# A change to a kernel

A Trainium2 kernel in raw Bass. Each change is traced through the code before it is run; then its result is given, and at the end why.

## The inputs

From the reference program:

~~~python
D_MODEL = 1024
BATCH = 1
SEQ = 256
DEPTH = 1
DEC_BATCH = 1
DEC_SEQ = 64
PAST_LEN = 512
CHUNK = 64
Q_BLOCK = 128
FOX_HD = 64
FOX_HEADS = (D_MODEL // 2) // FOX_HD
FOX_W = FOX_HEADS * FOX_HD
DIFF_HD = 64
DIFF_HEADS = (D_MODEL // 2) // (2 * DIFF_HD)
DIFF_W = DIFF_HEADS * 2 * DIFF_HD
MIX_WIDTH = FOX_W + DIFF_W
OFF_FQ = 0
OFF_FK = OFF_FQ + FOX_W
OFF_FV = OFF_FK + FOX_W
OFF_FF = OFF_FV + FOX_W
OFF_DQ = OFF_FF + FOX_HEADS
OFF_DK = OFF_DQ + DIFF_W
OFF_DV = OFF_DK + DIFF_W
IN_COLS = OFF_DV + DIFF_W
NUM_BUCKETS = 32
MAX_DISTANCE = 128
N_EXPERTS = 32
TOP_K = 4
D_FF = D_MODEL
SWIGLU_LIMIT = 7.0
SWIGLU_ALPHA = 1.702
PLE_DIM = 256
NORM_EPS = 1e-6
SUBLN_EPS = 1e-5
NEG_INF = -1e30
FORGET_BIAS_INIT = 2.0
kernel_name = "fox_diff_hybrid_moe_stream_step"
_drawn_inputs = setup_inputs
def setup_inputs(seed: int = 0) -> dict:
    key = jax.random.key(seed)
    ks = iter(jax.random.split(key, 40))
    f32 = jnp.float32
    def nrm(shape, scale=1.0):
        return jax.random.normal(next(ks), shape, f32) * scale
    inp = {}
    inp["x_prompt"] = nrm((BATCH, SEQ, D_MODEL))
    inp["x_sample"] = nrm((DEC_BATCH, DEC_SEQ, D_MODEL))
    inp["p_prompt"] = nrm((DEPTH, BATCH, SEQ, PLE_DIM))
    inp["p_sample"] = nrm((DEPTH, DEC_BATCH, DEC_SEQ, PLE_DIM))
    inp["cache_fox_k"] = nrm((DEPTH, DEC_BATCH, PAST_LEN, FOX_HEADS, FOX_HD))
    inp["cache_fox_v"] = nrm((DEPTH, DEC_BATCH, PAST_LEN, FOX_HEADS, FOX_HD))
    inp["cache_fox_logf"] = jax.nn.log_sigmoid(FORGET_BIAS_INIT + nrm((DEPTH, DEC_BATCH, PAST_LEN, FOX_HEADS)))
    inp["cache_diff_k"] = nrm((DEPTH, DEC_BATCH, PAST_LEN, DIFF_HEADS, 2, DIFF_HD))
    inp["cache_diff_v"] = nrm((DEPTH, DEC_BATCH, PAST_LEN, DIFF_HEADS, 2 * DIFF_HD))
    inp["g_mix"] = 1.0 + nrm((DEPTH, D_MODEL), 0.02)
    inp["w_in"] = nrm((DEPTH, D_MODEL, IN_COLS), D_MODEL ** -0.5)
    inp["b_forget"] = FORGET_BIAS_INIT + nrm((DEPTH, FOX_HEADS), 0.1)
    inp["diff_lambda"] = nrm((DEPTH, 4, DIFF_HD), 0.1)
    inp["diff_subln_g"] = 1.0 + nrm((DEPTH, 2 * DIFF_HD), 0.02)
    inp["rel_bias_table"] = nrm((NUM_BUCKETS, DIFF_HEADS), 0.1)
    inp["w_o"] = nrm((DEPTH, MIX_WIDTH, D_MODEL), MIX_WIDTH ** -0.5)
    inp["g_ffn"] = 1.0 + nrm((DEPTH, D_MODEL), 0.02)
    inp["w_router"] = nrm((DEPTH, D_MODEL, N_EXPERTS), D_MODEL ** -0.5)
    inp["b_router"] = nrm((DEPTH, N_EXPERTS), 0.01)
    inp["w_gate"] = nrm((DEPTH, N_EXPERTS, D_MODEL, D_FF), D_MODEL ** -0.5)
    inp["b_gate"] = nrm((DEPTH, N_EXPERTS, D_FF), 0.01)
    inp["w_up"] = nrm((DEPTH, N_EXPERTS, D_MODEL, D_FF), D_MODEL ** -0.5)
    inp["b_up"] = nrm((DEPTH, N_EXPERTS, D_FF), 0.01)
    inp["w_down"] = nrm((DEPTH, N_EXPERTS, D_FF, D_MODEL), D_FF ** -0.5)
    inp["b_down"] = nrm((DEPTH, N_EXPERTS, D_MODEL), 0.01)
    inp["g_ple"] = 1.0 + nrm((DEPTH, D_MODEL), 0.02)
    inp["w_ple_gate"] = nrm((DEPTH, D_MODEL, D_MODEL), D_MODEL ** -0.5)
    inp["w_ple_proj"] = nrm((DEPTH, PLE_DIM, D_MODEL), PLE_DIM ** -0.5)
    inp["g_final"] = 1.0 + nrm((D_MODEL,), 0.02)
    return inp
def setup_inputs(seed=0):
    import zlib
    import numpy as np
    out = dict(_drawn_inputs(seed))
    spreads = {}
    factors = {'b_gate': 8.0, 'b_up': 8.0, 'b_down': 8.0, 'g_ple': 44.966, 'g_final': 7.454}
    for name, (base, spread) in spreads.items():
        noise = np.random.default_rng([zlib.crc32(name.encode()), seed]).standard_normal(out[name].shape)
        drawn = base * np.exp(spread * noise) if base else spread * noise
        out[name] = jnp.asarray(drawn.astype(out[name].dtype))
    for name, factor in factors.items():
        out[name] = (out[name] * factor).astype(out[name].dtype)
    return out
~~~

## The kernel

This version passes the check below. Parts that the changes do not touch are left out, as marked.

~~~python
from contextlib import ExitStack
import itertools
import math
import numpy as np
import concourse.bass as bass
from concourse import mybir
F32 = mybir.dt.float32
BF16 = mybir.dt.bfloat16
I32 = mybir.dt.int32
U32 = mybir.dt.uint32
ALU = mybir.AluOpType
ACT = mybir.ActivationFunctionType
AXX = mybir.AxisListType.X
P = 128
D = 1024
DC = D // P
SEQ, DEC, PAST = 256, 64, 512
NTOK = SEQ + DEC
ROWS = [128, 128, 64]
COL = [64, 192, 0]
NT = 3
FH, HD = 8, 64
DH = 4
GW = 512
CHUNK = 64
OFF_FF = 3 * GW
NEG = -1e30
SCALE = 1.0 / math.sqrt(HD)
LAMBDA_INIT = 0.8 - 0.6 * math.exp(-0.3 * 0)
EPS, SUB_EPS = 1e-6, 1e-5
NE, TOPK = 32, 4
LIMIT, ALPHA = 7.0, 1.702
NB, MAXD = 32, 128
KEYS = PAST + NTOK
SLOTS = 64
RUNS = NTOK // SLOTS
EXTRA = NTOK * TOPK // (SLOTS + 1) + 1
STATIC = 4
DOUBLES = (6, 18)
ND = len(DOUBLES)
BASE = NE + ND
RIDERS = tuple(d + k + 1 for k, d in enumerate(DOUBLES))
ITEMS = BASE + EXTRA
COLS = ITEMS + 2
FAR = 4096
RING = 8
PPI = 6
GROUP = 4
LAST = (4, 5, 6, 7, 0, 1)
QC = 4
CHUNK_SLOTS = 8
SC = [(0, 128), (128, 384), (384, 960)]
SW = 960
BC = [(512, 640), (384, 640), (0, 576)]
BW = 640
def t5_ranges():
# ... lines 57 to 59 left out
    for rel in rels:
# ... lines 61 to 63 left out
        b = (nb if rel > 0 else 0) + (n if n < me else min(large, nb - 1))
        if out and out[-1][0] == b:
            out[-1][2] = rel
        else:
            out.append([b, rel, rel])
    return out, rels[0]
def build(nc, A, O):
    ctx = ExitStack()
    with ctx:
        def sb(name, shape, dt=F32):
            return ctx.enter_context(nc.sbuf_tensor(name, shape, dt))
        def sem(name):
            return ctx.enter_context(nc.semaphore(name))
        ps = ctx.enter_context(nc.psum_tensor("ps", [P, 8, 512], F32))
        psf = ps[:, :, :].rearrange("p b n -> p (b n)")
        ring = sb("ring", [P, RING, DC * 512])
        X = sb("X", [P, NT, D])
        H = sb("H", [P, NT, D])
        hT = sb("hT", [P, DC, NTOK])
        area = sb("area", [P, 9216])
        def piece4(slot):
            return ring[:, slot, :].rearrange("p (c n) -> p c n", c=QC)
        def piece(slot):
            return ring[:, slot, :].rearrange("p (c n) -> p c n", c=DC)
# ... lines 88 to 99 left out
        S = ring[:, 1, 0:4 * SW].rearrange("p (b n) -> p b n", b=4)
# ... lines 101 to 103 left out
        CT = ring[0:FH, 5, 3072:3072 + KEYS]
        a = 0
        def cut(n):
            nonlocal a
            a += n
            return area[:, a - n:a]
# ... lines 110 to 124 left out
        L = cut(NT * NE).rearrange("p (t n) -> p t n", t=NT)
# ... lines 126 to 147 left out
        prow = area[:, 9216 - NT * 256:9216].rearrange("p (t n) -> p t n", t=NT)
        assert a <= 9216 - NT * 256 and all(d % GROUP == GROUP - 2 for d in DOUBLES)
        ident = sb("ident", [P, P])
        below = sb("below", [P, P])
# ... lines 152 to 160 left out
        LF = sb("LF", [P, NT, FH])
        LC = sb("LC", [P, 4, FH])
# ... lines 163 to 203 left out
        yscr = nc.dram_tensor("expert_rows", [NTOK * TOPK * 2, GW], F32, kind="Internal").ap()
        cscr = nc.dram_tensor("running_logs", [FH, KEYS], F32, kind="Internal").ap()
        rvec = nc.dram_tensor("rel_vector", [DH, 768], F32, kind="Internal").ap()
        rscr = nc.dram_tensor("rel_by_distance", [DH, P, 769], F32, kind="Internal").ap()
# ... lines 208 to 217 left out
        hT_ps, hT_sb = sem("hT_ps"), sem("hT_sb")
        kc_ps, kc_sb = sem("kc_ps"), sem("kc_sb")
        ff_ps, zabs, lse, lf_ok = sem("ff_ps"), sem("zabs"), sem("lse"), sem("lf_ok")
        ct_ps, ct_sb = sem("ct_ps"), sem("ct_sb")
        u_ps, u_sb = sem("u_ps"), sem("u_sb")
        kr_ps, kr_sb = sem("kr_ps"), sem("kr_sb")
        s_ps, s_sb, exp_ok, prob_ok = sem("s_ps"), sem("s_sb"), sem("exp_ok"), sem("prob_ok")
        pt_ps, pt_sb, o_ps, o_sb = sem("pt_ps"), sem("pt_sb"), sem("o_ps"), sem("o_sb")
        sub_ss, sub_rstd, mixed_ok = sem("sub_ss"), sem("sub_rstd"), sem("mixed_ok")
        wo_ps, x1_ok = sem("wo_ps"), sem("x1_ok")
        hn_ps, hn_sb = sem("hn_ps"), sem("hn_sb")
        lg_ps, mask_ok, pos_ps, need_ps, top_ok, w_exp = sem("lg_ps"), sem("mask_ok"), sem("pos_ps"), sem("need_ps"), sem("top_ok"), sem("w_exp")
        y_out = sem("y_out")
        items_ok, scatter_turn = sem("items_ok"), sem("scatter_turn")
        wst = [sem(f"wst{i}") for i in range(RING)]
        piece_used = sem("piece_used")
        pick_ok, sel_ok, rows_ps, num_ps, rows_sb, rownum_ok = [sem(n) for n in ("pick_ok", "sel_ok", "rows_ps", "num_ps", "rows_sb", "rownum_ok")]
        tokT_ps, tok_ok, actT_ps, actT_ok = [sem(n) for n in ("tokT_ps", "tok_ok", "actT_ps", "actT_ok")]
        g_sb, sig_ok, up_sb, act_ok = sem("g_sb"), sem("sig_ok"), sem("up_sb"), sem("act_ok")
        lane_ps, tally_ps = sem("lane_ps"), sem("tally_ps")
        zero_ok, zero_out = sem("zero_ok"), sem("zero_out")
        pickw_ok, pickT_ps, pickT_sb, ret_ps = sem("pickw_ok"), sem("pickT_ps"), sem("pickT_sb"), sem("ret_ps")
        y_sb, rowi_ok, y_dma, yrow_free = sem("y_sb"), sem("rowi_ok"), sem("y_dma"), sem("yrow_free")
        pair_ok, need_ok, rank_ps, table_ps = sem("pair_ok"), sem("need_ok"), sem("rank_ps"), sem("table_ps")
        tail_in = [sem(f"tail_in{i}") for i in range(4)]
        yg = [[sem(f"yg{i}_{k}") for k in range(TOPK)] for i in range(NT)]
        x2_ok, pT_ps, pT_sb, pj_ps, pj_sb, gt_ps, tg_ok, x3_ok = [sem(n) for n in ("x2_ok", "pT_ps", "pT_sb", "pj_ps", "pj_sb", "gt_ps", "tg_ok", "x3_ok")]
        block = ctx.enter_context(nc.Block())
        OFF_D = OFF_FF + FH
        OFF = {(1, "q"): OFF_D, (1, "k"): OFF_D + GW, (1, "v"): OFF_D + 2 * GW, (0, "q"): 0, (0, "k"): GW, (0, "v"): 2 * GW}
        PRODUCTS = [(1, "q", 0), (1, "k", 0),
                    (1, "q", 1), (1, "k", 1), (1, "v", 0), (1, "v", 1), (1, "v", 2),
                    (1, "q", 2), (1, "k", 2),
                    (1, "q", 3), (1, "k", 3), (0, "v", 0),
                    (0, "q", 0), (0, "k", 0), (0, "v", 1),
                    (0, "v", 2), (0, "q", 1), (0, "k", 1),
                    (0, "q", 2), (0, "k", 2),
                    (0, "q", 3), (0, "k", 3)]
        BEFORE, EARLY = 2, 7
        FILL = [5, 2, 3, 3, 3, 2, 2, 0, 0]
        FILLED = [BEFORE + sum(FILL[:p]) for p in range(len(FILL) + 1)]
        assert FILLED[-1] == len(PRODUCTS)
        CHUNKS = [i for i, (x, kind, m) in enumerate(PRODUCTS) if kind != "v"]
        def product_bank(i):
            return (4, 7, 4, 7, 5, 6, 4)[i] if i < EARLY else 7
        def bank_before(i):
            return max([k for k in range(i) if product_bank(k) == product_bank(i)], default=None)
        def chunk(k):
            o = (k % CHUNK_SLOTS) * DC * P
            return chunks[:, o:o + DC * P].rearrange("p (c n) -> p c n", c=DC)
        def out_bank(i):
            return 6 + (i % 2 if i >= 8 else 0)
        def score_bank(u):
            return 2 * (u % 2)
        OUT_PRE = 10 * 16
        w_in = A["w_in"][0].rearrange("(c p) n -> p c n", p=P)
        w_o = A["w_o"][0].rearrange("(c p) n -> p c n", p=P)
        wexp = [A[n][0].rearrange("e (h p c) n -> e h p c n", h=2, c=QC) for n in ("w_gate", "w_up", "w_down")]
        UNITS = [(1, u // 2, u % 2) for u in range(8)] + [(0, h // 2, h % 2) for h in range(8)]
        OUTS = [(2 * i, 2 * i + 1) for i in range(DH)] + [(8 + h,) for h in range(FH)]
        OUT_OF = {u: i for i, us in enumerate(OUTS) for u in us}
        NU, NO = len(UNITS), len(OUTS)
        PAIRS = NU // 2
        def outs_of(p):
            return [i for i, us in enumerate(OUTS) if 0 <= p < PAIRS and us[0] // 2 == p]
        def lin(i, m, a=0):
            reg, c, step = i
            return c * m + a if reg is None else reg * (step * m) + (c * m + a)
        def item(i, d=0):
            return (i[0], i[1] + d, i[2])
        def at(c):
            return (None, c, 1)
        def slot_of(q):
            return q % RING
        def gate_bank(t):
            return (0, 2, 6)[t]
        def ple_bank(t):
            return (3, 6, 3)[t]
        FIRST = at(0)
        G_BANK, U_BANK, Y_BANK, ROWS_BANK, TOK_BANK, ACT_BANK, TAB_BANK, NUM_BANK = range(8)
        POS_BANKS, COUNT_BANK = (5, 5, 3), 4
        def down(tile, n):
            return tile[n * SLOTS:(n + 1) * SLOTS, :]
        @block.sync
        def _(sp):
            sp.dma_start(X[:, 0:2, :], A["x_prompt"][0].rearrange("(t p) n -> p t n", p=P)).then_inc(x_in, 16)
            sp.dma_start(X[0:DEC, 2, :], A["x_sample"][0]).then_inc(x_in, 16)
            for x, n in enumerate(("cache_fox_k", "cache_diff_k")):
                sp.dma_start(kcache[x], A[n].rearrange(RE[n], p=P)).then_inc(kc_in[x], 16)
            sp.dma_start(wff[:, :, :], w_in[:, :, OFF_FF:OFF_FF + FH]).then_inc(ff_in, 16)
            sp.dma_start(LC[:, :, :], A["cache_fox_logf"][0, 0].rearrange("(t p) h -> p t h", p=P)).then_inc(ff_in, 16)
            def load_chunk(k):
                x, kind, m = PRODUCTS[CHUNKS[k]]
                o = OFF[x, kind] + m * P
                sp.dma_start(chunk(k), w_in[:, :, o:o + P]).then_inc(wqk[k % CHUNK_SLOTS], 16)
            def load_values(x):
                sp.dma_start(wv, w_in[:, :, OFF[x, "v"]:OFF[x, "v"] + GW]).then_inc(wv_in, 16)
            for k in range(4):
                load_chunk(k)
            load_values(1)
            for k in range(4, CHUNK_SLOTS):
                load_chunk(k)
            for x, n in enumerate(("cache_fox_v", "cache_diff_v")):
                sp.dma_start(vcache[x], A[n].rearrange(RE[n], p=P)).then_inc(vc_in, 16)
            def load(e, s, slot):
                src = wexp[s // 2][bass.ds(e, 1), s % 2].rearrange("a p c n -> (a p) c n") if not isinstance(e, int) else wexp[s // 2][e, s % 2]
                sp.dma_start(piece4(slot), src).then_inc(wst[slot], 16)
            def load_logs(h):
                if h >= 2:
                    sp.wait_ge(s_sb, 2 * DH + h - 1)
                sp.dma_start(logs[:, h % 2, :], cscr[h:h + 1, :].to_broadcast([P, KEYS])).then_inc(logs_in[h % 2], 16)
            sp.wait_ge(ct_sb, 1)
            sp.dma_start(cscr[:, :], CT).then_inc(logs_out, 16)
            sp.wait_ge(logs_out, 16)
            load_logs(0)
            load_logs(1)
            sp.wait_ge(zero_ok, 1)
            sp.dma_start(yscr.rearrange("(p r) n -> p r n", p=P), zrow.unsqueeze(1).to_broadcast([P, NTOK * TOPK * 2 // P, GW])).then_inc(zero_out, 16)
            sp.wait_ge(u_ps, EARLY)
            load_values(0)
            for k in range(CHUNK_SLOTS, len(CHUNKS)):
                sp.wait_ge(u_ps, CHUNKS[k - CHUNK_SLOTS] + 1)
                load_chunk(k)
            for h in range(2, FH):
                load_logs(h)
            sp.wait_ge(u_ps, len(PRODUCTS))
            for h in range(2):
# ... lines 345 to 366 left out
            def loaded(i):
                return sp.value_load(loadtab[0:1, bass.ds(lin(i, 1), 1)], min_val=0, max_val=NE - 1)
            def load_all(ld):
                e = loaded(ld)
                for s in range(PPI):
                    sp.wait_ge(piece_used, lin(ld, PPI, s + 1 - RING))
                    load(e, s, slot_of(ld[1] * PPI + s))
# ... lines 374 to 384 left out
            def rows_back(t):
                r = ROWS[t]
                src = yscr[2 * t * P * TOPK:2 * (t * P + r) * TOPK, :].rearrange("(p k h) n -> p k (h n)", k=TOPK, h=2)
                sp.wait_ge(piece_used, nl * PPI + (t + 1))
                for k in range(TOPK):
                    sp.dma_start(Yg[t][0:r, k, :], src[:, k, :]).then_inc(yg[t][k], 16)
# ... lines 391 to 408 left out
            def link(ins):
                nonlocal n
                n += 1
                ins.then_inc(pool_seq, 1)
                pool.wait_ge(pool_seq, n)
            def tri(tile, base, width, op, fill):
                return g.affine_select(out=tile, in_=tile, compare_op=op, fill=fill, base=base,
                                       pattern=[[1, width]], channel_multiplier=-1)
# ... lines 417 to 427 left out
            def power(tile, width, scale, eps, src_sem, src_n, dst_sem):
                pool.wait_ge(src_sem, src_n)
                link(g.tensor_scalar(tile, tile, scale, eps, ALU.mult, ALU.add))
                g.tensor_tensor(tile, tile, half[0:tile.shape[0], 0:width], ALU.pow).then_inc(dst_sem, 1)
            def norm_power(k, t):
                power(ss[0:ROWS[t], k, t:t + 1], 1, 1.0 / D, EPS, sumsq, NT * k + t + 1, rstd_ok)
# ... lines 434 to 500 left out
        def _(act_e):
            s = nc.scalar
            n = 0
            def link(ins):
                nonlocal n
                n += 1
                ins.then_inc(act_seq, 1)
                act_e.wait_ge(act_seq, n)
# ... lines 509 to 512 left out
            def squares(k, t):
                r = ROWS[t]
                out = H[0:r, t, :] if k < 2 else Yg[t][0:r, k - 2, :]
                s.activation(out, X[0:r, t, :], ACT.Square, accum_out=ss[0:r, k, t:t + 1]).then_inc(sumsq, 1)
            def evac_T(k, gi):
                for j, c in enumerate((4, 5, 6, 7, 0, 1, 2, 3)):
                    act_e.wait_ge(hT_ps, DC * k + j + 1)
                    s.activation(hT[:, c, :], ps[:, c, 0:NTOK], ACT.Copy, scale=gT[:, 8 * gi + c:8 * gi + c + 1]).then_inc(hT_sb, 1)
            act_e.wait_ge(x_in, 32)
            for t in range(NT):
                squares(0, t)
            s.dma_start(bf[:, :], A["b_forget"].to_broadcast([P, FH])).then_inc(small_in, 16)
            s.dma_start(dlam, A["diff_lambda"].rearrange("a b c -> a (b c)").to_broadcast([P, 4 * HD])).then_inc(small_in, 16)
            s.dma_start(subg[:, :], A["diff_subln_g"].to_broadcast([P, P])).then_inc(small_in, 16)
            s.dma_start(br[:, :], A["b_router"].to_broadcast([P, NE])).then_inc(small_in, 16)
            s.dma_start(gE[:, :, :], A["g_ffn"][0].rearrange("(h p c) -> p h c", h=2, c=QC)).then_inc(small_in, 16)
            s.dma_start(wr[:, :, :], A["w_router"][0].rearrange("(c p) n -> p c n", p=P)).then_inc(small_in, 16)
            act_e.wait_ge(gT_sb, 1)
            evac_T(0, 0)
            act_e.wait_ge(zabs, 1)
            act_e.wait_ge(consts, 2)
            link(s.activation(z[:, 2, :], z[:, 1, :], ACT.Exp, scale=-1.0))
            s.activation(z[:, 3, :], z[:, 2, :], ACT.Ln, bias=ones[:, 0:1]).then_inc(lse, 1)
            def evac_product(i):
                x, kind, m = PRODUCTS[i]
                act_e.wait_ge(u_ps, i + 1)
                b = product_bank(i)
                if kind == "q":
                    ins = s.activation(qT[x][:, m, :], ps[:, b, 0:NTOK], ACT.Copy, scale=SCALE)
                elif kind == "k":
                    ins = s.activation(kT[x][:, m, PAST:KEYS], ps[:, b, 0:NTOK], ACT.Copy)
                elif m < 2:
                    ins = s.activation(vnew[x][:, m, :], ps[:, b, :], ACT.Copy)
                else:
                    for n in range(2):
                        ins = s.activation(vnew[x][0:DEC, m, n * 256:(n + 1) * 256], down(ps[:, b, 0:256], n), ACT.Copy)
                ins.then_inc(u_sb, 1)
            for i in range(BEFORE):
                evac_product(i)
            act_e.wait_ge(zabs, 2)
            s.activation(lam[:, 2:4], lam[:, 0:2], ACT.Exp).then_inc(lse, 1)
            def evac_PT(i):
                act_e.wait_ge(pt_ps, i + 1)
                if i >= 2:
                    act_e.wait_ge(o_ps, i - 1)
                s.activation(PTs[:, i % 2, 0:384], ps[:, 4, 0:384], ACT.Copy)
                s.activation(PTs[:, i % 2, 384:640], ps[:, 5, 0:256], ACT.Copy)
                s.activation(PTs[0:64, i % 2, 640:704], ps[0:64, 5, 256:320], ACT.Copy).then_inc(pt_sb, 1)
            def evac_O(i):
                act_e.wait_ge(o_ps, i + 1)
                w, c0 = (P, GW + i * P) if i < DH else (HD, (i - DH) * HD)
                for t in range(NT):
                    r = ROWS[t]
                    u = OUTS[i][0]
                    last = s.activation(H[0:r, t, c0:c0 + w], ps[0:r, out_bank(i), t * P:t * P + w], ACT.Copy,
                                        scale=ri[0:r, u, t:t + 1])
                last.then_inc(o_sb, 1)
            def exponents(u):
                act_e.wait_ge(s_sb, u + 1)
                for t in range(NT):
                    r = ROWS[t]
                    v = S[0:r, u % 4, SC[t][0]:SC[t][1]]
                    last = s.activation(v, v, ACT.Exp, bias=mx[0:r, u, t:t + 1], accum_out=rs[0:r, u, t:t + 1])
                last.then_inc(exp_ok, 1)
            for p in range(PAIRS + 1):
                fills = iter(range(FILLED[p], FILLED[p + 1]))
                outs = outs_of(p - 1)
                for i in itertools.islice(fills, 1):
                    evac_product(i)
                last = p == PAIRS - 1
                if p < PAIRS and not last:
                    exponents(2 * p)
                if not outs:
                    exponents(1)
                for j, o in enumerate(outs):
                    evac_PT(o)
                    if j == 0 and last:
                        exponents(2 * p)
                    if j == 0 and p < PAIRS:
                        exponents(2 * p + 1)
                    for i in itertools.islice(fills, 1):
                        evac_product(i)
                    evac_O(o)
                for i in fills:
                    evac_product(i)
            for j, c in enumerate((4, 5, 6, 7, 0, 1, 2, 3)):
                act_e.wait_ge(hT_ps, DC + j + 1)
                s.activation(hT[:, c, :], ps[:, c, 0:NTOK], ACT.Copy).then_inc(hT_sb, 1)
            for t in range(NT):
                act_e.wait_ge(x1_ok, 2 * (t + 1))
                squares(1, t)
            for t in range(NT):
                r = ROWS[t]
                act_e.wait_ge(top_ok, t + 1)
                s.activation(w4[0:r, t, :], top[0:r, t, 0:TOPK], ACT.Exp, bias=wsum[0:r, 0, t:t + 1],
                             accum_out=wsum[0:r, 1, t:t + 1]).then_inc(w_exp, 1)
            def token_rows(i):
                act_e.wait_ge(rows_ps, lin(i, 1, 1))
                s.activation(tok_rows, ps[:, ROWS_BANK, :], ACT.Copy).then_inc(rows_sb, 1)
            def gate_sigmoid(i):
                act_e.wait_ge(g_sb, lin(i, 1, 1))
                s.activation(sig, gate, ACT.Sigmoid, scale=ALPHA).then_inc(sig_ok, 1)
            def act_columns(i):
                act_e.wait_ge(actT_ps, lin(i, 1, 1))
                s.activation(actT.rearrange("p c n s -> p (c n s)"), ps[:, ACT_BANK, :], ACT.Copy).then_inc(actT_ok, 1)
            def down_rows(i):
                act_e.wait_ge(yrow_free, lin(i, 1, 1))
                s.activation(yrow, ps[:, Y_BANK, :], ACT.Copy).then_inc(y_sb, 1)
            def trip(i, ld=None):
                gate_sigmoid(i)
                token_rows(item(i, 1))
                act_columns(i)
                act_e.wait_ge(piece_used, lin(ld or i, PPI, 6))
                down_rows(i)
            def double(k):
                a, b = at(RIDERS[k] - 1), at(RIDERS[k])
                token_rows(b)
                gate_sigmoid(a)
                gate_sigmoid(b)
                act_columns(a)
                token_rows(item(b, 1))
                act_e.wait_ge(lane_ps, 3 * k + 3)
                down_rows(a)
                act_columns(b)
                act_e.wait_ge(piece_used, PPI * DOUBLES[k] + 6)
                down_rows(b)
            token_rows(FIRST)
            act_e.wait_ge(pT_ps, 1)
            act_e.wait_ge(tok_ok, 1)
            s.activation(pT[0], ps[:, ACT_BANK, 0:NTOK], ACT.Copy)
            s.activation(pT[1], ps[:, Y_BANK, 0:NTOK], ACT.Copy).then_inc(pT_sb, 1)
            trip(FIRST)
            act_e.wait_ge(items_ok, 1)
            nl = act_e.value_load(cnti[0:1, 0:1], min_val=NE - 1, max_val=NE + EXTRA - 1)
            n1 = nl + ND
            with act_e.Fori(0, DOUBLES[0] - 1) as j:
                trip((j, 1, 1))
            double(0)
            with act_e.Fori(DOUBLES[0], DOUBLES[1] - 1) as j:
                trip((j, 2, 1), (j, 1, 1))
            double(1)
            with act_e.Fori(DOUBLES[1], nl - 1) as j:
                trip((j, 3, 1), (j, 1, 1))
            def side_rows(t):
                act_e.wait_ge(pj_ps, t + 1)
                if t < 2:
                    ins = s.activation(ple[:, t, :], psf[:, ple_bank(t) * 512:(ple_bank(t) + 2) * 512], ACT.Copy)
                else:
                    for h in range(2):
                        ins = s.activation(ple[0:DEC, t, h * GW:(h + 1) * GW], down(ps[:, ple_bank(t), :], h), ACT.Copy)
                ins.then_inc(pj_sb, 1)
# ... lines 664 to 673 left out
            def evac_tile(t):
                r = ROWS[t]
                act_e.wait_ge(hT_ps, 2 * DC + t + 1)
                for c in range(DC):
                    ins = s.activation(hT[:, c, COL[t]:COL[t] + r], ps[:, 4 + c // 4, (c % 4) * P:(c % 4) * P + r],
                                       ACT.Copy, scale=gT[:, 16 + c:17 + c])
                ins.then_inc(hT_sb, 1)
# ... lines 681 to 684 left out
            for t in range(NT):
                r = ROWS[t]
                for h in range(2):
# ... lines 688 to 691 left out
                    s.activation(tsig[0:r, h * GW:(h + 1) * GW], src, ACT.Sigmoid, scale=ss[0:r, 2, t:t + 1] if t < 2 else 1.0).then_inc(tg_ok, 1)
                    if h == 0 and t + 1 < NT:
                        evac_tile(t + 1)
                act_e.wait_ge(x3_ok, t + 1)
                squares(3, t)
        @block.tensor
        def _(pe):
            T = nc.tensor
            def mm(out, lhsT, rhs, first, last):
                return T.matmul(out, lhsT, rhs, start=first, stop=last)
# ... lines 702 to 704 left out
            def rows_to_T(k, order, guard):
                for c in order:
                    guard(c)
                    for t in range(NT):
                        r = ROWS[t]
                        last = T.transpose(ps[:, c, COL[t]:COL[t] + r], H[0:r, t, c * P:(c + 1) * P], ident[0:r, 0:r])
                    last.then_inc(hT_ps, 1)
            def cached_keys(x, guard):
                pe.wait_ge(kc_in[x], 16)
                for m in range(4):
                    guard(m)
                    for t in range(4):
                        last = T.transpose(ps[:, 4 * x + m, t * P:(t + 1) * P], kcache[x][:, t, m * P:(m + 1) * P], ident[:, :])
                    last.then_inc(kc_ps, 1)
# ... lines 719 to 749 left out
            def project(i):
                x, kind, m = PRODUCTS[i]
                b = product_bank(i)
                if kind == "v":
                    pe.wait_ge(wv_in, 16 * (2 - x))
                else:
                    k = CHUNKS.index(i)
                    pe.wait_ge(wqk[k % CHUNK_SLOTS], 16 * (k // CHUNK_SLOTS + 1))
                if bank_before(i) is not None:
                    pe.wait_ge(u_sb, bank_before(i) + 1)
                elif b in (5, 6):
                    pe.wait_ge(ct_sb, 1)
                for c in range(DC):
                    if kind != "v":
                        last = mm(ps[:, b, 0:NTOK], chunk(k)[:, c, :], hT[:, c, :], c == 0, c == DC - 1)
                    elif m < 2:
                        last = mm(ps[:, b, :], hT[:, c, COL[m]:COL[m] + P], wv[:, c, :], c == 0, c == DC - 1)
                    else:
                        for n in range(2):
                            last = mm(down(ps[:, b, 0:256], n), hT[:, c, 0:DEC], wv[:, c, n * 256:(n + 1) * 256], c == 0, c == DC - 1)
                last.then_inc(u_ps, 1)
            pe.wait_ge(kc_sb, 8)
            for i in range(BEFORE):
                project(i)
            cumsums()
            def scores(p):
                x, m, hb = UNITS[2 * p]
                pe.wait_ge(u_sb, PRODUCTS.index((x, "k", m)) + 1)
                if p > 0:
                    pe.wait_ge(s_sb, 2 * p)
                parts = []
                for t in range(NT):
                    lo, hi = SC[t]
                    key0 = {0: PAST + DEC, 1: PAST + DEC, 2: 0}[t]
                    cuts = [lo] + ([512] if lo < 512 < hi else []) + [hi]
                    for a0, a1 in zip(cuts, cuts[1:]):
                        parts.append((t, a0, a1, key0 + a0 - lo))
                for n, (t, a0, a1, k0) in enumerate(parts):
                    r = ROWS[t]
                    for hb in range(2):
                        pb, o = 64 * hb, 512 * score_bank(hb)
                        last = mm(psf[0:r, o + a0:o + a1], qT[x][pb:pb + HD, m, COL[t]:COL[t] + r], kT[x][pb:pb + HD, m, k0:k0 + a1 - a0], True, True)
                        if n == len(parts) - 1:
                            last.then_inc(s_ps, 1)
            def transpose_probs(i):
                pe.wait_ge(prob_ok, i + 1)
                if i >= 1:
                    pe.wait_ge(pt_sb, i)
                B = S[:, OUTS[i][0] % 4, :]
                for j in range(3):
                    T.transpose(ps[:, 4, j * P:(j + 1) * P], B[:, j * P:(j + 1) * P], ident[:, :])
                for j in range(4):
                    T.transpose(ps[:, 5, j * DEC:(j + 1) * DEC], B[0:DEC, 384 + j * P:384 + (j + 1) * P], ident[0:DEC, 0:DEC])
                T.transpose(ps[0:DEC, 5, 4 * DEC:5 * DEC], B[0:DEC, 896:960], ident[0:DEC, 0:DEC]).then_inc(pt_ps, 1)
            def values(i):
                x, w, c0 = (1, P, i * P) if i < DH else (0, HD, (i - DH) * HD)
                pe.wait_ge(pt_sb, i + 1)
                b = out_bank(i)
                if i == 9:
                    pe.wait_ge(u_sb, len(PRODUCTS))
                elif i > 0:
                    pe.wait_ge(o_sb, i - 1 if i > 9 else i)
                PT = PTs[:, i % 2, :]
                mm(ps[:, b, 0:w], PT[:, 0:P], vnew[x][:, 0, c0:c0 + w], True, True)
                mm(ps[:, b, P:P + w], PT[:, P:2 * P], vnew[x][:, 0, c0:c0 + w], True, False)
                mm(ps[:, b, P:P + w], PT[:, 2 * P:3 * P], vnew[x][:, 1, c0:c0 + w], False, True)
                for j in range(4):
                    mm(ps[0:DEC, b, 2 * P:2 * P + w], PT[:, 384 + j * DEC:384 + (j + 1) * DEC], vcache[x][:, j, c0:c0 + w], j == 0, False)
                mm(ps[0:DEC, b, 2 * P:2 * P + w], PT[0:DEC, 640:704], vnew[x][0:DEC, 2, c0:c0 + w], False, True).then_inc(o_ps, 1)
            def new_key_rows():
                pe.wait_ge(u_sb, len(PRODUCTS))
                pe.wait_ge(s_sb, NU)
                for g8 in range(8):
                    x, m = g8 // 4, g8 % 4
                    if g8 >= 4:
                        pe.wait_ge(kr_sb, 2 * (g8 - 3))
                    for t in range(NT):
                        r = ROWS[t]
                        last = T.transpose(ps[0:r, g8 % 4, t * P:(t + 1) * P], kT[x][:, m, PAST + COL[t]:PAST + COL[t] + r], ident[:, :])
                    last.then_inc(kr_ps, 1)
            for p in range(PAIRS + 1):
                if p < PAIRS:
                    scores(p)
                if p == 1:
                    pe.wait_ge(u_sb, EARLY)
                    pe.wait_ge(ct_sb, 1)
                    pe.wait_ge(vc_in, 32)
                fills = iter(range(FILLED[p], FILLED[p + 1]))
                for i in itertools.islice(fills, 1):
                    project(i)
                for o in outs_of(p - 1):
                    transpose_probs(o)
                    for i in itertools.islice(fills, 1):
                        project(i)
                    values(o)
                for i in fills:
                    project(i)
                if p == PAIRS - 1:
                    new_key_rows()
            pe.wait_ge(o_sb, NO)
            pe.wait_ge(mixed_ok, 1)
            pe.wait_ge(kr_sb, 16)
            rows_to_T(1, (4, 5, 6, 7, 0, 1, 2, 3), lambda c: None)
            def project_out(t, h):
                r = ROWS[t]
                for c in range(DC):
                    last = mm(ps[0:r, 2 * t + h, :], hT[:, c, COL[t]:COL[t] + r], wout[h][:, c, :], c == 0, c == DC - 1)
                last.then_inc(wo_ps, 1)
            def project_out_sample():
                for c in range(DC):
                    for h in range(2):
                        last = mm(down(ps[:, 4, :], h), hT[:, c, 0:DEC], wout[h][:, c, :], c == 0, c == DC - 1)
                        if c == DC - 1:
                            last.then_inc(wo_ps, 1)
            def normed_to_T(t):
                r = ROWS[t]
                if t > 0:
                    pe.wait_ge(hn_sb, t)
                for c in range(DC):
                    pe.wait_ge(x1_ok, 2 * t + 1 + c // 4)
                    last = T.transpose(ps[:, 6 + c // 4, (c % 4) * P:(c % 4) * P + r], X[0:r, t, c * P:(c + 1) * P], ident[0:r, 0:r])
                last.then_inc(hn_ps, 1)
            def logits(t):
                r = ROWS[t]
                pe.wait_ge(hn_sb, t + 1)
                pe.wait_ge(x1_ok, t + 1)
                for c in range(DC):
                    last = mm(ps[0:r, t, 0:NE], hT[:, c, COL[t]:COL[t] + r], wr[:, c, :], c == 0, c == DC - 1)
                last.then_inc(lg_ps, 1)
            pe.wait_ge(hT_sb, 2 * DC)
            pe.wait_ge(wout_in, 32)
            project_out(0, 0)
            project_out(0, 1)
            project_out(1, 0)
            normed_to_T(0)
            project_out(1, 1)
            pe.wait_ge(small_in, 16 * 6)
            logits(0)
            normed_to_T(1)
            project_out_sample()
            logits(1)
            normed_to_T(2)
            logits(2)
            def positions(t, t2):
                r = ROWS[t]
                pe.wait_ge(mask_ok, t2 + 1)
                return mm(ps[0:r, POS_BANKS[t], t * NE:(t + 1) * NE], (ones if t2 < t else below)[0:ROWS[t2], 0:r], mask[0:ROWS[t2], t2, :], t2 == 0, t2 == t)
            def counts(t):
                r = ROWS[t]
                pe.wait_ge(mask_ok, t + 1)
                return mm(ps[:, COUNT_BANK, NT * NE:NT * NE + 1], mask4[0:r, t, :], ones[0:r, 0:1], t == 0, t == NT - 1)
            pe.wait_ge(x1_ok, 2 * NT)
            for t, t2 in ((0, 0), (1, 0), (1, 1), (2, 0), (2, 1)):
                positions(t, t2)
            for t in range(NT):
                pe.wait_ge(mask_ok, t + 1)
                if t == 2:
                    counts(0)
                    counts(1)
# ... lines 909 to 912 left out
            def gather(i):
                pe.wait_ge(pick_ok, lin(i, 1, 1))
                for t in range(NT):
                    r = ROWS[t]
                    for n in range(2):
                        last = mm(down(ps[:, ROWS_BANK, :], n), pick[0:r, t, :], H[0:r, t, n * GW:(n + 1) * GW], t == 0, t == NT - 1)
                last.then_inc(rows_ps, 1)
                for t in range(NT):
                    r = ROWS[t]
                    for n in range(2):
                        last = mm(down(ps[:, NUM_BANK, 0:1], n), pick[0:r, t, :], slotc[0:r, t:t + 1], t == 0, t == NT - 1)
                last.then_inc(num_ps, 1)
            def columns_of(rows, b):
                for c in range(QC):
                    last = T.transpose(ps[:, b, c * P:(c + 1) * P], rows[:, c::QC], ident[:, :])
                return last
            def tokens(i):
                pe.wait_ge(rows_sb, lin(i, 1, 1))
                columns_of(tok_rows, TOK_BANK).then_inc(tokT_ps, 1)
            def bias(r, b):
                for n in range(2):
                    mm(down(ps[:, b, :], n), sel, bparts[:, r, n * GW:(n + 1) * GW], True, False)
            def rows_of(ld, s, stat, b):
                w = piece4(slot_in(ld, s))
                for c in range(QC):
                    for n in range(2):
                        last = mm(down(ps[:, b, :], n), stat[:, c, s % 2, :], w[:, c, n * GW:(n + 1) * GW], False, s % 2 == 1 and c == QC - 1)
                return last
            def slot_in(ld, s):
                return LAST[s] if ld[2] == 1 and ld[0] is not None else slot_of(ld[1] * PPI + s)
            def wait_piece(ld, s):
                reg, c, step = ld
                if reg is None:
                    pe.wait_ge(wst[slot_in(ld, s)], 16 * ((c * PPI + s) // RING + 1))
                elif step == GROUP:
                    pe.wait_ge(wst[slot_in(ld, s)], reg * (16 * GROUP * PPI // RING) + 16 * ((c * PPI + s) // RING + 1))
                else:
                    pe.wait_ge(wst[LAST[s]], reg * 16 + 16 * (((NE - 2) * PPI + s) // RING + 1 + c - (NE - 2)))
            def product(ld, s, stat, b):
                wait_piece(ld, s)
                rows_of(ld, s, stat, b).then_inc(piece_used, 1)
# ... lines 954 to 1020 left out
            def side_columns():
                pe.wait_ge(tail_in[2], 32)
                for c in range(2):
                    for t in range(NT):
                        r = ROWS[t]
                        last = T.transpose(ps[:, (ACT_BANK, Y_BANK)[c], COL[t]:COL[t] + r], prow[0:r, t, c * P:(c + 1) * P], ident[0:r, 0:r])
                last.then_inc(pT_ps, 1)
            def tables():
                side_columns()
                pe.wait_ge(pair_ok, 1)
                mm(ps[0:1, TAB_BANK, 128:128 + EXTRA], eid, pairs, True, True)
                mm(ps[:, TAB_BANK, 160:160 + EXTRA], pair_of, pairs, True, True).then_inc(table_ps, 1)
# ... lines 1033 to 1061 left out
            def project_ple(t):
                r = ROWS[t]
                b = ple_bank(t)
                for c in range(2):
                    for h in range(2):
                        out = ps[0:r, b + h, :] if t < 2 else down(ps[:, b, :], h)
                        last = mm(out, pT[c][:, COL[t]:COL[t] + r], wproj[:, c, h * GW:(h + 1) * GW], c == 0, c == 1)
                last.then_inc(pj_ps, 1)
            def returned(t):
                r = ROWS[t]
                for h in range(2):
                    out = ps[:, (0, 6)[t] + h, :] if t < 2 else down(ps[:, Y_BANK, :], h)
                    last = mm(out, down(pickT, h)[:, COL[t]:COL[t] + r], down(yrow, h), True, True)
                last.then_inc(ret_ps, 1)
            def tile_to_T(t):
                r = ROWS[t]
                if t < 2:
                    pe.wait_ge(x2_ok, t + 1)
                else:
                    pe.wait_ge(rows_ok, 2 * NT + 1)
                rows = X[0:r, t, :] if t < 2 else rows2[0:r, :]
                for c in range(DC):
                    last = T.transpose(ps[:, 4 + c // 4, (c % 4) * P:(c % 4) * P + r], rows[:, c * P:(c + 1) * P], ident[0:r, 0:r])
                last.then_inc(hT_ps, 1)
# ... lines 1086 to 1119 left out
            for t in range(NT):
# ... lines 1121 to 1131 left out
                for h in range(2):
                    for c in range(DC):
                        last = mm(ps[0:r, gate_bank(t) + h, :], hT[:, c, COL[t]:COL[t] + r], wple[:, c, h * GW:(h + 1) * GW], c == 0, c == DC - 1)
                    last.then_inc(gt_ps, 1)
                    if h == 0 and t + 1 < NT:
                        tile_to_T(t + 1)
        @block.vector
        def _(dve):
            V = nc.vector
            n = 0
            def link(ins):
                nonlocal n
                n += 1
                ins.then_inc(dve_seq, 1)
                dve.wait_ge(dve_seq, n)
            def scaled_rows(k, t):
                r = ROWS[t]
                dve.wait_ge(rstd_ok, NT * k + t + 1)
                return V.tensor_scalar(H[0:r, t, :], X[0:r, t, :], ss[0:r, k, t:t + 1], None, ALU.mult)
# ... lines 1151 to 1184 left out
            def new_key_rows():
                for g8 in range(8):
                    x, m = g8 // 4, g8 % 4
                    dve.wait_ge(kr_ps, g8 + 1)
                    V.tensor_copy(krow[x][:, 0:2, m * P:(m + 1) * P],
                                  ps[:, g8 % 4, 0:2 * P].rearrange("p (t n) -> p t n", t=2)).then_inc(kr_sb, 1)
                    V.tensor_copy(krow[x][0:DEC, 2, m * P:(m + 1) * P], ps[0:DEC, g8 % 4, 2 * P:3 * P]).then_inc(kr_sb, 1)
            def scores(u):
                x, m, hb = UNITS[u]
                dve.wait_ge(s_ps, u + 1)
                if u >= 4:
                    dve.wait_ge(pt_ps, OUT_OF[u - 4] + 1)
                o = 512 * score_bank(u)
                h = u - 2 * DH
                if x == 0:
                    dve.wait_ge(logs_in[h % 2], 16 * (h // 2 + 1))
                for t in range(NT):
                    r = ROWS[t]
                    src, dst = psf[0:r, o + SC[t][0]:o + SC[t][1]], S[0:r, u % 4, SC[t][0]:SC[t][1]]
                    if x == 1:
                        ins = V.tensor_tensor(dst, src, relb[0:r, m, BC[t][0]:BC[t][1]], ALU.add)
                    else:
                        k0 = 0 if t == 2 else PAST + DEC
                        ins = V.scalar_tensor_tensor(dst, src, cq[0:r, t, h:h + 1], logs[0:r, h % 2, k0:k0 + SC[t][1] - SC[t][0]],
                                                     ALU.add, ALU.subtract)
                link(ins)
                if x == 0:
                    for t in range(NT):
                        r = ROWS[t]
                        own = S[0:r, u % 4, SC[t][1] - r:SC[t][1]]
                        ins = V.tensor_tensor(own, own, causal[0:r, PAST:PAST + r], ALU.add)
                    link(ins)
                for t in range(NT):
                    r = ROWS[t]
                    ins = V.tensor_reduce(mx[0:r, u, t:t + 1], S[0:r, u % 4, SC[t][0]:SC[t][1]], AXX, ALU.max)
                link(ins)
                for t in range(NT):
                    r = ROWS[t]
                    ins = V.tensor_scalar(mx[0:r, u, t:t + 1], mx[0:r, u, t:t + 1], -1.0, None, ALU.mult)
                ins.then_inc(s_sb, 1)
            def weights(i):
# ... lines 1226 to 1243 left out
                ins.then_inc(prob_ok, 1)
            for p in range(PAIRS):
                scores(2 * p)
                scores(2 * p + 1)
                for o in outs_of(p):
                    weights(o)
# ... lines 1250 to 1280 left out
            def add_out(t, h):
                r = ROWS[t]
                dve.wait_ge(wo_ps, 2 * t + h + 1)
                src = ps[0:r, 2 * t + h, :] if t < 2 else down(ps[:, 4, :], h)
                V.tensor_tensor(X[0:r, t, h * GW:(h + 1) * GW], src, X[0:r, t, h * GW:(h + 1) * GW], ALU.add).then_inc(x1_ok, 1)
            def normed_T(t):
                r = ROWS[t]
                dve.wait_ge(hn_ps, t + 1)
                V.tensor_tensor(hT[:, :, COL[t]:COL[t] + r], psf[:, 6 * 512:8 * 512].rearrange("p (c n) -> p c n", n=P)[:, :, 0:r],
                                gT[:, 8:16].unsqueeze(2).to_broadcast([P, DC, r]), ALU.mult).then_inc(hn_sb, 1)
# ... lines 1291 to 1339 left out
            def picks(i, e):
                V.tensor_copy(slotc, slotv[:, :, bass.ds(e, 1)].rearrange("p t a -> p (t a)"))
                for t in range(NT):
                    r = ROWS[t]
                    ins = V.tensor_scalar(pick[0:r, t, :], iota_s[0:r, :], posm[0:r, t, bass.ds(e, 1)], first[0:r, bass.ds(lin(i, 1), 1)],
                                          ALU.subtract, ALU.is_equal)
                ins.then_inc(pick_ok, 1)
            def selected(e):
                V.tensor_copy(sel, ident_e[:, bass.ds(e, 1)].to_broadcast([3 * NE, SLOTS])).then_inc(sel_ok, 1)
            def row_table(i):
                dve.wait_ge(num_ps, lin(i, 1, 1))
                V.tensor_scalar(rowtab[:, bass.ds(lin(i, 1), 1)], ps[:, NUM_BANK, 0:1], 2.0, far[:, 0:1], ALU.mult, ALU.add).then_inc(rownum_ok, 1)
            def token_columns(i, tokT=tokT):
                dve.wait_ge(tokT_ps, lin(i, 1, 1))
                g = gE[:, :, :].rearrange("p h c -> p c h").unsqueeze(3).to_broadcast([P, QC, 2, SLOTS])
                V.tensor_tensor(tokT, ps[:, TOK_BANK, :].rearrange("p (c n s) -> p c n s", c=QC, n=2), g, ALU.mult).then_inc(tok_ok, 1)
            def expert_of(i):
                return i[1] if i[0] is None and i[1] < STATIC else dve.value_load(itemtab[0:1, bass.ds(lin(i, 1), 1)], min_val=0, max_val=NE - 1)
            def gate_rows(i, b):
                V.tensor_scalar(gate, ps[:, b, :], LIMIT, None, ALU.min).then_inc(g_sb, 1)
                dve.wait_ge(sig_ok, lin(i, 1, 1))
                V.tensor_tensor(gate, gate, sig, ALU.mult)
            def act_rows(i, b):
                V.tensor_scalar(up, ps[:, b, :], LIMIT, -LIMIT, ALU.min, ALU.max).then_inc(up_sb, 1)
                dve.wait_ge(up_sb, lin(i, 1, 1))
                V.scalar_tensor_tensor(act, up, 1.0, gate, ALU.add, ALU.mult).then_inc(act_ok, 1)
            def row_numbers(i):
                dve.wait_ge(yrow_free, lin(i, 1, 1))
                V.tensor_copy(rowi[:, 0:1], rowtab[:, bass.ds(lin(i, 1), 1)]).then_inc(rowi_ok, 1)
            def trip(i, ld=None):
                ld = ld or i
                dve.wait_ge(piece_used, lin(ld, PPI, 2))
                gate_rows(i, G_BANK)
                dve.wait_ge(piece_used, lin(ld, PPI, 4))
                act_rows(i, U_BANK)
                row_table(item(i, 1))
                picks(item(i, 2), expert_of(item(i, 2)))
                selected(expert_of(item(i, 1)))
                token_columns(item(i, 1))
                row_numbers(i)
# ... lines 1380 to 1405 left out
            def exchange(place, e):
                V.tensor_scalar(swap, iota_e, float(place), None, ALU.is_equal)
                V.tensor_scalar(there, order, e, None, ALU.is_equal)
                V.tensor_scalar(moved[:, 0:1], order[:, place:place + 1], -1.0, e, ALU.mult, ALU.add)
                link(V.tensor_scalar(moved[:, 1:2], order[:, place:place + 1], e, None, ALU.subtract))
                link(V.scalar_tensor_tensor(here, swap, moved[:, 0:1], order, ALU.mult, ALU.add))
                link(V.scalar_tensor_tensor(order, there, moved[:, 1:2], here, ALU.mult, ALU.add))
# ... lines 1413 to 1492 left out
            def tlink(ins):
                nonlocal cnt_tail
                cnt_tail += 1
                ins.then_inc(dve_seq, 1)
                dve.wait_ge(dve_seq, n0 + cnt_tail)
            def combine(t):
                r = ROWS[t]
                for k in range(TOPK):
                    dve.wait_ge(yg[t][k], 16)
                    ins = V.scalar_tensor_tensor(X[0:r, t, :], Yg[t][0:r, k, :], w4[0:r, t, k:k + 1], X[0:r, t, :], ALU.mult, ALU.add)
                    if k < TOPK - 1:
                        tlink(ins)
                return ins
            def add_returned(t):
                r = ROWS[t]
                dve.wait_ge(ret_ps, t + 1)
                for h in range(2):
                    src = ps[0:r, (0, 6)[t] + h, :] if t < 2 else down(ps[:, Y_BANK, :], h)
                    ins = V.tensor_tensor(X[0:r, t, h * GW:(h + 1) * GW], src, X[0:r, t, h * GW:(h + 1) * GW], ALU.add)
                return ins
            def close(t):
                r = ROWS[t]
                dve.wait_ge(rstd_ok, 3 * NT + t + 1)
                V.scalar_tensor_tensor(H[0:r, t, :], X[0:r, t, :], ss[0:r, 3, t:t + 1], gfin[0:r, :], ALU.mult, ALU.mult).then_inc(rows_ok, 1)
# ... lines 1517 to 1539 left out
RE = {"cache_fox_k": "a b (t p) h d -> p (a b t) (h d)", "cache_fox_v": "a b (t p) h d -> p (a b t) (h d)",
      "cache_diff_k": "a b (t p) h m d -> p (a b t) (h m d)", "cache_diff_v": "a b (t p) h d -> p (a b t) (h d)"}
_INS = ["x_prompt", "x_sample", "p_prompt", "p_sample", "cache_fox_k", "cache_fox_v", "cache_fox_logf", "cache_diff_k",
# ... lines 1543 to 1545 left out
_OUTS = [("y_prompt", (1, SEQ, D)), ("y_sample", (1, DEC, D)),
# ... lines 1547 to 1550 left out
_SHAPES = {"fk": (FH, HD), "fv": (FH, HD), "dk": (DH, 2, HD), "dv": (DH, 2 * HD)}
def kernel(**inputs):
# ... lines 1553 to 1556 left out
    for name in _INS:
        arr = np.ascontiguousarray(inputs[name])
        arrays["in_" + name] = arr
        ins[name] = nc.dram_tensor("in_" + name, arr.shape, F32, kind="ExternalInput").ap()
    for name, shape in _OUTS:
        outs[name] = nc.dram_tensor("out_" + name, shape, F32, kind="ExternalOutput").ap()
# ... lines 1563 to 1572 left out
~~~

## The check

Each version is built for the chip and then run in the instruction-level simulator with its race detector on. The run must end, and the outputs must be finite and agree with the reference within bounds. A version can fail by a data race, a semaphore race, a deadlock, NaN or inf, wrong values, a read of memory that it has not written, or a refusal by the build. The simulator fills memory that was never written with NaN and refuses most reads of bytes that still belong to an earlier tile.

## Change 1, to the kernel above

~~~diff
--- before.py
+++ after.py
@@ -278,6 +278,7 @@
         OUT_OF = {u: i for i, us in enumerate(OUTS) for u in us}
         NU, NO = len(UNITS), len(OUTS)
         PAIRS = NU // 2
+        LAST_FILL = 6
         def outs_of(p):
             return [i for i, us in enumerate(OUTS) if 0 <= p < PAIRS and us[0] // 2 == p]
         def lin(i, m, a=0):
@@ -580,14 +581,14 @@
                 for i in itertools.islice(fills, 1):
                     evac_product(i)
                 last = p == PAIRS - 1
+                if last:
+                    exponents(2 * p)
                 if p < PAIRS and not last:
                     exponents(2 * p)
                 if not outs:
                     exponents(1)
                 for j, o in enumerate(outs):
                     evac_PT(o)
-                    if j == 0 and last:
-                        exponents(2 * p)
                     if j == 0 and p < PAIRS:
                         exponents(2 * p + 1)
                     for i in itertools.islice(fills, 1):
@@ -828,7 +829,7 @@
                         last = T.transpose(ps[0:r, g8 % 4, t * P:(t + 1) * P], kT[x][:, m, PAST + COL[t]:PAST + COL[t] + r], ident[:, :])
                     last.then_inc(kr_ps, 1)
             for p in range(PAIRS + 1):
-                if p < PAIRS:
+                if p < PAIRS - 1:
                     scores(p)
                 if p == 1:
                     pe.wait_ge(u_sb, EARLY)
@@ -842,6 +843,8 @@
                     for i in itertools.islice(fills, 1):
                         project(i)
                     values(o)
+                    if o == LAST_FILL:
+                        scores(PAIRS - 1)
                 for i in fills:
                     project(i)
                 if p == PAIRS - 1:
~~~

### Trace

1. Hunks in order.
   - `LAST_FILL = 6` is a new plain integer beside `PAIRS = 8`.
   - The scalar loop at p = 7 moves `exponents(14)` from after `evac_PT(8)` to before it. It touches S slot 2, `s_sb` and `exp_ok`.
   - The tensor loop's head call `scores(p)` now stops at p = 6.
   - `scores(7)` is issued after `values(6)`. It touches PSUM banks 0 to 3, `s_ps`, and waits on `u_sb` and `s_sb`.

2. Count the calls. `outs_of(4)` is [4, 5], `outs_of(5)` is [6, 7], `outs_of(6)` is [8, 9] and `outs_of(7)` is [10, 11]. The tensor loop walks `outs_of(p - 1)`, so o = 6 occurs once, at p = 6. `scores(0)` to `scores(6)` come from the head of the loop, `scores(7)` from the new call, and `s_ps` still ends at 16 in unit order. On the scalar side, p = 0 gives 0 and 1, and p = 6 gives 12 and 13. p = 7 gives 14 once, then 15 at j = 0. p = 8 gives none.

3. Are the operands of `scores(7)` ready? `FILLED` runs 2, 7, 9, 12, 15, 18, 20, 22, 22, 22. At p = 6 the fills are 20 and 21, the q and k chunks (0, 3). `project(20)` runs before the outputs, and `project(21)` between `transpose_probs(6)` and `values(6)`. Both are therefore issued before `scores(7)`. Its wait is `u_sb` >= 22, met by `evac_product(21)`, and covers q as well because evacuations go in order.

4. Can that wait form a cycle? At p = 6 the scalar queue, up to `evac_O(6)`, is evac 20, exponents 12, `evac_PT(6)`, exponents 13, evac 21, `evac_O(6)`.
   - `evac_PT(6)` needs `pt_ps` 7 and `o_ps` 5. `transpose_probs(6)` and `values(4)` supply them, both ahead of the new call.
   - Exponents 13 needs `s_sb` 14. Vector unit 13 needs `s_ps` 14 from `scores(6)`, `pt_ps` 6, and logs for h = 5.
   - Evac 21 needs `u_ps` 22, and `project(21)` waits only for `u_sb` 21.
   - `values(6)` needs `pt_sb` 7 and `o_sb` 6, the latter from `evac_O(5)` at p = 5.

   Nothing here needs tensor work behind `scores(7)`, so this path drains.

5. Do banks 0 to 3 still have a reader? `scores(7)` waits `pe.wait_ge(s_sb, 2 * p)`, that is 14. Unit 13 increments `s_sb` on its last `tensor_scalar`, which follows linked reads of banks 2 and 3. Unit 12 finished earlier on the same queue, its PSUM reads also followed by a `link`. The neighbours write elsewhere: `values(6)` bank 6, transposes banks 4 and 5, products bank 7. The Trainium skill's PSUM page makes bank and quadrant the collision unit, and these are disjoint. Every score matmul is a start-and-stop group, so clearing `has_written` bits loses no open sum.

6. Could vector unit 14 now overwrite S slot 2 while unit 10 is being transposed? Its own wait is `pt_ps` >= `OUT_OF[10] + 1` = 7, the completion of `transpose_probs(6)`. Unit 15 waits for 8, from `transpose_probs(7)`. That transpose is issued after `scores(7)` and needs `prob_ok` 8 and `pt_sb` 7. The weights for output 7 precede unit 12 on the vector queue, so no loop closes there.

7. The earlier `exponents(14)` needs `s_sb` 15. Before unit 14 the vector queue runs weights 8 and 9, whose body is partly left out. Exponents 12 and 13 were already issued at p = 6, so `exp_ok` 14 does not depend on p = 7. Unit 14 itself needs `s_ps` 15 and `pt_ps` 7, plus `logs_in[0]` 64. `load_logs(6)` waits `s_sb` 13. None of these needs `evac_PT(8)`, now behind exponents 14. For unit 15, `load_logs(7)` waits `s_sb` 14, also available.

8. Does anything late rely on the old place? `new_key_rows` overwrites banks 0 to 3 at the end of p = 7, and waits `s_sb` 16, past both last score reads. `values(9)` takes bank 7 behind `u_sb` 22. `evac_PT(8)` still waits `pt_ps` 9 and `o_ps` 7 before reusing the PTs slot. The exponent for unit 14 writes S slot 2 and its own `rs` column, touching no PTs slot.

9. Is the semaphore use still ordered? `s_ps` 15 and 16 cannot arrive before the vector queue has passed its wait for 14, because `scores(7)` waits `s_sb` 14. Each semaphore keeps one incrementing engine and a rising count.

10. No fault is found in the printed lines. The riskiest new access is the early write of banks 0 to 3 by `scores(7)`, closed by `pe.wait_ge(s_sb, 2 * p)` with value 14. The riskiest new wait is `u_sb` 22 inside p = 6, closed by `project(21)` standing before `values(6)`. The left-out body of `weights` leaves a small doubt. The forecast is a pass.

Verdict before the run: it passes the check (chance of passing: 92 in 100).

### Result

The version passed the check.

## Why change 1 passed

A near version deadlocked:

~~~text
DeadlockException: Deadlock detected!
simulate(): machine quiescent with 11 timeline(s) still parked — deadlock:
  Core 0: ACT waits for DVE, DVE waits for PE, PE waits for ACT.
  The program has branches, so an instruction said to be still to come may never run.
  Core 0: ACT is stuck at I-941 (Activation, kernel.py:576): s_sb (Sem151) is 14 and must be >= 15. DVE I-4992 (TensorScalarPtr, kernel.py:1226) would add 1, but comes 12 instructions after I-4977, where DVE is stuck; 1 more instruction would add to it.
[cut]
~~~

From that version to this one:

~~~diff
--- before.py
+++ after.py
@@ -279,5 +279,5 @@
         NU, NO = len(UNITS), len(OUTS)
         PAIRS = NU // 2
-        LAST_FILL = 8
+        LAST_FILL = 6
         def outs_of(p):
             return [i for i, us in enumerate(OUTS) if 0 <= p < PAIRS and us[0] // 2 == p]
~~~

The weak point is `exponents(2 * p)` at p = 7, which now stands before `evac_PT(8)`. It needs `s_sb` 15. Vector unit 14 supplies that only after `s_ps` 15, and `scores(7)` supplies `s_ps` 15.

With `LAST_FILL = 6`, the tensor queue issues `scores(7)` at p = 6, right after `values(6)`. That call waits for `pt_sb` 7 from `evac_PT(6)`, which is ahead of exponents 14 on the scalar queue. `scores(7)` itself waits for `u_sb` 22 and `s_sb` 14, both supplied by p = 6 work. Nothing in the chain lies behind exponents 14.

With `LAST_FILL = 8`, `scores(7)` follows `values(8)`, whose `pe.wait_ge(pt_sb, i + 1)` asks for 9. Only `evac_PT(8)` gives that, and it sits behind exponents 14. The message shows this ring: ACT at I-941 with `s_sb` 14 where 15 is needed, DVE waiting for PE, PE waiting for ACT. The cut message does not print the last two semaphores; likely they are `s_ps` and `pt_sb`.

The deciding rule comes from the code: each queue's waits block everything behind them, so the work feeding a moved wait must not stand behind something that wait holds back.

On a chip. No chip run of this version is shown, and a pass in the simulator leaves that open.

The trace in hindsight. The forecast was right. Step 7 decided it: exponents 14 needs `s_ps` 15 and nothing that waits for `evac_PT(8)`. Step 4 completes it, since `values(6)` needs `pt_sb` only at 7, and `o_sb` 6 from `evac_O(5)` at p = 5. The recount agrees: `FILLED` reaches 22 at p = 7, outputs 6 and 7 fall at p = 6, `s_ps` ends at 16, and `logs_in[0]` is 64 for head 6. One wording in step 4 is too strong: `project(21)` does not wait only for `u_sb` 21, since it also waits for its chunk on `wqk[7]` at 32. That load needs only `u_ps` 11, long supplied, so the conclusion of the step stands. Steps 6 and 7 rested partly on the left-out body of `weights`; the run settles that doubt for this schedule. The trace did not name `pt_sb` 9, the wait that closes the ring when the call comes one pair later.

To carry over. When a wait is moved earlier on one in-order queue, follow its producer on the other queues and check that no instruction ahead of that producer waits for work now placed behind the moved wait; here the exact output index after which `scores(7)` is issued decides it.
